# A change to a kernel

A Trainium2 kernel in raw Bass. Each change is traced through the code before it is run; then its result is given, and at the end why.

## The inputs

From the reference program:

~~~python
D_MODEL = 1024
BATCH = 1
SEQ = 128
DEPTH = 1
DEC_BATCH = 1
DEC_SEQ = 512
PAST_LEN = 256
GRID_W = 64
RET_HEADS = 4
RET_KD = D_MODEL // 8
RET_VD = D_MODEL // 4
RET_CHUNK = 128
DIFF_HEADS = 8
DIFF_HD = D_MODEL // 16
Q_BLOCK = 128
ROPE_BASE = 10000.0
N_GROUPS = 4
EXPERTS_PER_GROUP = 8
N_EXPERTS = N_GROUPS * EXPERTS_PER_GROUP
EXPERT_TOP_K = 2
EXPERT_FF = D_MODEL // 4
NORM_EPS = 1e-6
RET_QK_W = RET_HEADS * RET_KD
RET_V_W = RET_HEADS * RET_VD
DIFF_QK_W = DIFF_HEADS * 2 * DIFF_HD
DIFF_V_W = DIFF_HEADS * 2 * DIFF_HD
IN_WIDTHS = (RET_QK_W, RET_QK_W, RET_V_W, RET_V_W, DIFF_QK_W, DIFF_QK_W, DIFF_V_W, D_MODEL, D_MODEL)
IN_SPLITS = tuple(sum(IN_WIDTHS[:i + 1]) for i in range(len(IN_WIDTHS) - 1))
IN_W = sum(IN_WIDTHS)
kernel_name = 'hybrid_retention_diffattn_hmoe_diffusion_step'
F32 = jnp.float32
~~~

The reference program's inputs, by name, type and shape:

~~~text
x_prompt: float32 [1, 128, 1024]
x_sample: float32 [1, 512, 1024]
cache_diff_k: float32 [1, 1, 256, 8, 2, 64]
cache_diff_v: float32 [1, 1, 256, 8, 128]
state_ret_fwd: float32 [1, 1, 4, 128, 256]
state_ret_bwd: float32 [1, 1, 4, 128, 256]
c: float32 [1, 1024]
c_ctx: float32 [1024]
w_ada: float32 [1, 1024, 6144]
b_ada: float32 [1, 6144]
norm1_g: float32 [1, 1024]
norm2_g: float32 [1, 1024]
w_in: float32 [1, 1024, 8192]
ret_decay_fwd: float32 [1, 4]
ret_decay_bwd: float32 [1, 4]
ret_norm_g: float32 [1, 1024]
diff_lambda_q1: float32 [1, 64]
diff_lambda_k1: float32 [1, 64]
diff_lambda_q2: float32 [1, 64]
diff_lambda_k2: float32 [1, 64]
diff_subln_g: float32 [1, 128]
w_ret_o: float32 [1, 1024, 1024]
w_diff_o: float32 [1, 1024, 1024]
w_o: float32 [1, 1024, 1024]
router_group_w: float32 [1, 1024, 4]
router_group_b: float32 [1, 4]
router_expert_w: float32 [1, 1024, 32]
router_expert_b: float32 [1, 32]
moe_w_gate: float32 [1, 32, 1024, 256]
moe_w_up: float32 [1, 32, 1024, 256]
moe_w_down: float32 [1, 32, 256, 1024]
final_norm_g: float32 [1024]
~~~

## The kernel

This version passes the check below. Parts that the changes do not touch are left out, as marked.

~~~python
from contextlib import ExitStack
import numpy as np
import concourse.bass as bass
from concourse import mybir
F32 = mybir.dt.float32
F32R = mybir.dt.float32r
BF16 = mybir.dt.bfloat16
I32 = mybir.dt.int32
U32 = mybir.dt.uint32
ALU = mybir.AluOpType
ACT = mybir.ActivationFunctionType
AXX = mybir.AxisListType.X
P = 128
D = 1024
# ... lines 15 to 20 stand in the diff
AH, DH = 8, 64
CTX = 256
KEYS = 512 + CTX
GRP, EPG, NE, FF = 4, 8, 32, 256
# ... lines 25 to 32 left out
def host_constants():
# ... lines 34 to 53 left out
    at, off = 0, {}
# ... lines 55 to 72 left out
    at, roff = 0, {}
# ... lines 74 to 77 left out
def build(nc, a, o, coff, roff, nconst, nroute):
    ctx = ExitStack()
    with ctx:
# ... lines 81 to 90 left out
        def at(kb, n, kb_end=None):
            v = arena[:, int(kb * KB):int(kb * KB) + n]
            return v
        def split_at(name, kb, k, n, dt=F32R):
            return nc.alloc_sbuf_tensor_at(name, [P, k, n], dt, offset=arena_base + int(kb * 1024))
        def tiles(kb, t, n):
            return at(kb, t * n).rearrange("p (t n) -> p t n", t=t)
        setup_n = coff["ident"][0]
        const, const0 = sb("const", [P, nconst - setup_n]), at(20, setup_n)
        def C(k):
            lo, hi = coff[k]
            return const0[:, lo:hi] if lo < setup_n else const[:, lo - setup_n:hi - setup_n]
# ... lines 103 to 120 stand in the diff
        state_f, state_out = at(50, D), tiles(54, 2, D)
        rqT, rkT = at(62, N512), at(64, N512)
        qf, qb = at(66, N512), at(68, N512)
        sm, ks = at(70, N512), tiles(72, 2, N512)
        square_t = at(76, D)
        qT = [at(50 + 2.5 * i, N512 + P) for i in range(2)]
        kT = [at(58 + 3.5 * i, KEYS + P) for i in range(2)]
        probs = at(67, 2 * KEYS).rearrange("p (c n) -> p c n", c=2)
        mixed = at(73, KEYS)
        mixedT = [at(76 + 3 * i, KEYS) for i in range(2)]
        ada_place = [at(kb, 4 * N512) for kb in (178, 186, 138, 146, 118, 126, 158, 166)]
        ada_slot = lambda i: i if i < KC else i % 2
        ada_turn = lambda i: 1 if i < KC else (i - KC) // 2 + 2
        bias_rows, mod_rows = tiles(50, 3, N512), tiles(56, 3, N512)
        rows = at(62, P)
        rows_t = at(62.5, P)
        ccol = at(63, KC * 32).rearrange("p (k m) -> p k m", k=KC)
        lam_in = at(64, 4 * DH).rearrange("p (v n) -> p v n", v=4)
# ... lines 139 to 163 stand in the diff
            def __init__(self, kb, end):
                self.kb, self.end = kb, end
            def __call__(self, n, dt=F32):
                words = n if dt == F32 else n // 2
                v = at(self.kb, words)
                self.kb += -(-words // 8) / 32
                assert self.kb <= self.end, (self.kb, self.end)
# ... lines 171 to 177 stand in the diff
        e_top = early(NT)
# ... lines 179 to 188 stand in the diff
        hot_row = late(2 * NT * 3 * NE, BF16).rearrange("p (x v n) -> p x v n", v=3, n=NE)
        g_diff = by_tile(late(NT * GRP))
        e_max = late(2 * NT).rearrange("p (k t) -> p k t", k=2)
        g_sum, e_x, e_den = late(NT), late(NT), late(NT)
        rk_s, ob_s, qq, has, place_o = [late(2 * NT) for _ in range(5)]
        cnt, over_at, ov_f, to_f = late(NE), late(NE), late(OVER), late(PAIRS)
        pads = [late(NE + 16) for _ in range(3)]
        over, over_end = pads[0][:, 16:16 + NE], pads[1][:, 16:16 + NE]
        cmp_r = late(2 * NT * 9).rearrange("p (x m) -> p x m", m=9)
# ... lines 198 to 209 left out
        cols = sb("cols", [P, 25])
# ... lines 211 to 231 left out
        ps = ctx.enter_context(nc.psum_tensor("ps", [P, 8, N512], F32))
        B = lambda i: ps[:, i, :]
        psf = ps[:].rearrange("p b n -> p (b n)")
        score = [psf[:, (2 + 2 * c) * N512:(2 + 2 * c) * N512 + KEYS] for c in range(2)]
# ... lines 236 to 242 stand in the diff
        off = dict(rq=0, rk=512, rv0=1024, rv1=1536, rg0=2048, rg1=2560, dq0=3072, dq1=3584, dk0=4096,
                   dk1=4608, dv0=5120, dv1=5632, gr0=6144, gr1=6656, gd0=7168, gd1=7680)
        SECTIONS = ["rq", "rk", "rv0", "rv1", "dq0", "dk0", "dv0", "rg0", "rg1", "gr0", "gr1", "gd0", "gd1", "dq1", "dk1", "dv1",
                    "wr0", "wr1", "wd0", "wd1", "wo0", "wo1"]
# ... lines 247 to 252 stand in the diff
            else:
                m = {"wr": a["w_ret_o"], "wd": a["w_diff_o"], "wo": a["w_o"]}[s[:2]][0]
                c = 512 * int(s[2])
            return m[:, c + N256 * hh:c + N256 * (hh + 1)].rearrange("(k p) n -> p k n", p=P)
        plan = []
        dense = []
        def put_dense(*item):
            plan.append(("dense", len(dense)))
            dense.append(item)
        def emit(item):
            if item[0] in ("cv", "split"):
                plan.append(item)
            else:
                put_dense(*item)
# ... lines 267 to 275 stand in the diff
            return unit(s, 0) + unit(s, 1)
        def transposed(what, t):
            return [x for half in range(2) for x in (("T4", what, t, half), ("split", what, t, half))]
        def with_left(what, items):
            out = transposed(what, 0) + transposed(what, 1)
            for item in items:
                out.append(item)
                if item[0] == "mm" and item[2] + 2 < NT:
                    out += transposed(what, item[2] + 2)
            return out
# ... lines 286 to 288 left out
        for item in with_left("h", unit("rq", 0)) + unit("rq", 1) + [x for s in ("rk", "rv0", "rv1") for x in section(s)]:
# ... lines 290 to 308 left out
        for item in [x for s in ("dq0", "dk0", "dv0") for x in section(s)]:
# ... lines 310 to 315 left out
        for s, hh, half in (("rg0", 0, None), ("rg0", 1, None), ("rg1", 0, 0), ("rg1", 1, 1)):
            for item in unit(s, hh):
                emit(item)
                if half is not None and item[0] == "mm" and item[2]:
                    put_dense("T4", "o", item[2] - 1, half)
            if half is not None:
                put_dense("T4", "o", PT, half)
        def prep(h, i):
            put_dense("T4", "prep", h, i)
        steps = [(h, t) for h in range(AH) for t in range(NT)]
        def attention(half, work):
            for i in range(3):
# ... lines 328 to 338 stand in the diff
                if j:
                    plan.append(("AT", s - 1))
                for item in share[j]:
                    emit(item)
                if t in (1, 2, 3) and h in extra:
                    prep(*extra[h][t - 1])
                if j:
                    plan.append(("PV", s - 1))
                    if t == 0:
                        plan.append(("H", h - 1))
            plan.append(("AT", mine[-1]))
            plan.append(("PV", mine[-1]))
            plan.append(("H", 4 * half + 3))
        attention(0, [x for s in ("gr0", "gr1", "gd0", "gd1") for x in section(s)])
# ... lines 353 to 373 stand in the diff
        for t in range(NT):
            if t + 2 < NT:
                put_dense("mm", "wo1", t + 2, 0)
            if t:
                plan.append(("R", t - 1, 1))
            plan.append(("R", t, 0))
            put_dense("mm", "wo1", t, 1)
            plan.append(("L", t, 0))
# ... lines 382 to 387 left out
        where = {(item[:3] if item[0] == "mm" else item): n for n, item in enumerate(dense)}
        def final_engine(n):
            kind, what = dense[n][0], dense[n][1]
# ... lines 391 to 400 left out
        for item in dense:
# ... lines 402 to 404 left out
        for item in dense:
# ... lines 406 to 408 left out
        split_n = {x: n + 1 for n, x in enumerate(splits)}
        x1_done, x1_most, k = {}, {}, 0
        for item in dense:
# ... lines 412 to 415 left out
                    x1_most[item[2]] = k
        wr_items = [n for n, item in enumerate(dense) if item[0] == "mm" and item[1][:2] == "wr"]
        spill_at = {}
# ... lines 419 to 426 stand in the diff
        sc_before = 0
        order = {}
        in_bank = {}
        for e in plan:
# ... lines 431 to 447 left out
        rope_done, gate_done, merged = sem("rope_done"), sem("gate_done"), sem("merged")
# ... lines 449 to 453 left out
        tanh_done = sem("tanh_done")
        w_rounded, w_split, x_rounded, x_split = sem("w_rounded"), sem("w_split"), sem("x_rounded"), sem("x_split")
        st_gate, ld_gr, ld_gd = [sem(f"st_gate{i}") for i in range(4)], [sem(f"ld_gr{i}") for i in range(4)], sem("ld_gd")
# ... lines 457 to 471 left out
        (ov_free, ov_idx, ov_x, ov_w, ov_xt, ov_xr, ov_gu, ov_tanh, ov_half, ov_act, ov_aT, ov_ar, ov_dn, ov_y,
         ov_st) = (sem("ov_" + x) for x in ("free", "idx", "x", "w", "xt", "xr", "gu", "tanh", "half",
# ... lines 474 to 481 left out
        def wait_freed(eng, n):
            e, v = freed[n]
            eng.wait_ge(freed_a if e == "A" else freed_d, v)
        def free(ins, n):
            ins.then_inc(freed_a if freed[n][0] == "A" else freed_d, 1)
        @block.sync
        def _(sp):
# ... lines 489 to 502 left out
            def load_w(i):
                if i >= 2:
                    sp.wait_ge(pe_dense, end_of[i - 2] + 1)
                sp.dma_start(w_raw[i % 2], section_source(*UNITS[i])).then_inc(ld_w[i % 2], 16)
# ... lines 507 to 522 left out
            def mod_out():
                for r in (1, 2):
                    sp.wait_ge(ada_rows, r + 1)
                    for j in range(4):
                        c0 = (4 * r + j) * N512
                        sp.dma_start(mod_dram[:, c0:c0 + N512], mod_rows[32 * j:32 * j + 2, r, :]).then_inc(st_mod, 16)
# ... lines 529 to 539 left out
            def keys_out(half):
                c0 = N512 * half
                wait_freed(sp, where[("mm", f"dk{half}", PT)])
                sp.dma_start(o["out_k"][0, 0].rearrange("t h c d -> t (h c d)")[:, c0:c0 + N512], dk[:, PT, :]).then_inc(st_kv[half], 16)
            def values_out(half):
                c0 = N512 * half
# ... lines 546 to 562 stand in the diff
                sp.dma_start(ctx_v, a["cache_diff_v"][0, 0].rearrange("(t p) h d -> p t (h d)", p=P)[:, :, c0:c0 + N512]).then_inc(ld_ctx[half], 16)
            def residual():
                sp.wait_ge(pe_pv, 40)
                wait_freed(sp, wr_items[-1])
# ... lines 567 to 574 left out
            def load_gate_up(e, slot):
                for g, w in enumerate((a["moe_w_gate"], a["moe_w_up"])):
                    sp.dma_start(w_gu[slot][:, g, :, :], w[0, e].rearrange("(p k) f -> p k f", p=P)).then_inc(ld_gu[slot], 16)
            def load_down(e, slot):
                sp.dma_start(w_dn[slot], a["moe_w_down"][0, e].rearrange("(p k) n -> p k n", p=P)).then_inc(ld_dn[slot], 16)
# ... lines 580 to 582 left out
            for e in plan:
# ... lines 584 to 595 left out
                elif e[0] == "N" and e[1] < NT - 2:
                    t = e[1]
                    sp.wait_ge(h2_ready, t + 1)
                    sp.dma_start(h2_dram[t * P:(t + 1) * P, :], h2[t % 2]).then_inc(st_h2[t % 2], 16)
# ... lines 600 to 612 left out
                elif e[0] == "dense":
# ... lines 614 to 627 left out
                    if n == last_of["dv1"]:
                        for x in st_gate:
# ... lines 630 to 632 left out
                    elif n == last_of["wr1"]:
                        sp.wait_ge(pe_dense, n + 1)
                        sp.dma_start(gd_t, gates_dram[1]).then_inc(ld_gd, 16)
                    elif n == last_of["wo1"]:
# ... lines 637 to 643 stand in the diff
                            sp.dma_start(shift2[:, i, :], mod_dram[i, 3 * D:4 * D].partition_broadcast(P)).then_inc(ld_row2, 16)
            sp.wait_ge(pe_logits, NT)
            load_gate_up(5, 5)
            load_down(4, 4)
# ... lines 648 to 677 left out
            with sp.If(n_over > 0):
                with sp.Fori(0, OVER // 2) as j:
                    with sp.If(n_over > 2 * j):
                        sp.wait_ge(ov_free, j + 1)
                        for i in range(2):
                            e = sp.value_load(ov_exp[0:1, bass.ds(2 * j + i, 1)], min_val=0, max_val=NE - 1)
                            for g, w in enumerate((a["moe_w_gate"], a["moe_w_up"])):
                                sp.dma_start(w_gu[i][:, g, :, :], w[0, bass.ds(e, 1)].rearrange("o (p k) f -> p (o k) f", p=P)).then_inc(ov_w, 16)
                            sp.dma_start(w_dn[i], a["moe_w_down"][0, bass.ds(e, 1)].rearrange("o (p k) n -> p (o k) n", p=P)).then_inc(ov_w, 16)
# ... lines 687 to 704 left out
        def _(pe):
# ... lines 706 to 730 left out
            def dense_item(n):
                item = dense[n]
# ... lines 733 to 735 left out
                if item[0] == "mm":
                    _, s, t, hh = item
                    i = unit_at[(s, hh)]
                    if t == 0:
# ... lines 740 to 751 stand in the diff
                        h, i = t, half
                        c0 = P * (h % 4)
                        hf = h // 4
                        if i == 0:
                            pe.wait_ge(rope_done, rope_at[(f"dq{hf}", PT - 1)])
                            src = [dq[:, q, c0:c0 + P] for q in range(4)]
                        elif i == 1:
                            pe.wait_ge(rope_done, rope_at[(f"dk{hf}", PT - 1)])
                            src = [dk[:, q, c0:c0 + P] for q in range(4)]
                        else:
                            pe.wait_ge(ld_ctx[hf], 32)
                            wait_freed(pe, where[("mm", f"dk{hf}", PT)])
                            src = [ctx_k[:, 0, c0:c0 + P], ctx_k[:, 1, c0:c0 + P], dk[:, PT, c0:c0 + P], dq[:, PT, c0:c0 + P]]
                    else:
                        if what == "h":
                            pe.wait_ge(xn_ready, t + 1)
                            buf = xn
# ... lines 769 to 780 stand in the diff
                mm.then_inc(pe_dense, 1)
            def update(e):
                _, u, half, b = e
                dirn, t = UPDATES[u]
# ... lines 785 to 817 left out
            for e in plan:
# ... lines 819 to 877 left out
                elif e[0] == "S":
                    s = e[1]
                    h, t = steps[s]
                    if t == 0:
                        wait_freed(pe, where[("T4", "prep", h, 2)])
# ... lines 883 to 909 left out
                elif e[0] == "PV":
                    s = e[1]
                    h, t = steps[s]
                    c0 = P * (h % 4)
# ... lines 914 to 916 left out
                    if t == 0:
                        wait_freed(pe, where[("mm", f"dv{h // 4}", PT)])
# ... lines 919 to 1061 left out
        def _(act):
# ... lines 1063 to 1068 left out
            act.activation(rows_t[0:16, :], rows[0:16, :], ACT.Tanh, scale=0.5).then_inc(act_set, 1)
# ... lines 1070 to 1076 left out
            act.activation(dec_e[:], dec_n[:], ACT.Exp, scale=-1.0).then_inc(act_set, 1)
# ... lines 1078 to 1088 left out
            def scale_copy(dst, src, s, b=None):
                if b is None:
                    return act.activation(dst, src, ACT.Copy, scale=s)
                return act.activation(dst, src, ACT.Identity, scale=s, bias=b)
            def dense_item(n):
                item = dense[n]
                src = B(n % 2)
                if item[0] == "T4":
                    if freed[n][0] != "A":
                        return
                    _, what, t, half = item
                    act.wait_ge(pe_dense, n + 1)
                    if what == "prep":
                        h, i = t, half
                        if i == 0:
                            if h < 2:
                                act.wait_ge(dve_set, 8)
                            ins = act.copy(qT[h % 2][:, 0:N512], src)
                        elif i == 1:
                            ins = act.copy(kT[h % 2][:, 0:512], src)
                        else:
                            act.copy(kT[h % 2][:, 512:KEYS + P], src[:, 0:3 * P])
                            ins = act.copy(qT[h % 2][:, N512:N512 + P], src[:, 3 * P:4 * P])
                    else:
                        s = 1 if t == PT else 0
                        if what == "h":
# ... lines 1115 to 1132 stand in the diff
                kind = s[:2]
# ... lines 1134 to 1140 stand in the diff
                        act.wait_ge(pe_rt, NT)
# ... lines 1142 to 1148 stand in the diff
                    if v == 0:
                        act.wait_ge(gate_done, len(gate_at))
                    if v >= 4:
                        act.wait_ge(st_gate[v % 4], 16 * (v // 4))
                    free(act.activation(gate_t[:, v % 4, :], src, ACT.Tanh, scale=0.5), n)
                    return
                if kind == "dv" or kind == "dk":
                    if s[2] == "1" and t == PT:
                        act.wait_ge(st_kv[0], 16 * 2)
                if s == "dq0" and t == 0:
                    act.wait_ge(dve_set, 6)
                dst = {"rq": rq, "rk": rk, "rv": rv, "dq": dq, "dk": dk, "dv": dv}[kind]
# ... lines 1161 to 1169 stand in the diff
                elif e[0] == "split":
                    high_part(*e[1:])
                elif e[0] == "Q":
                    t = e[1]
# ... lines 1174 to 1188 left out
                elif e[0] == "cv":
                    i = e[1]
                    act.wait_ge(ld_w[i % 2], 16 * (i // 2 + 1))
                    act.copy(w_hi[i % 2][:], w_raw[i % 2]).then_inc(w_rounded, 1)
                elif e[0] == "RT":
# ... lines 1194 to 1203 left out
                    act.copy(rkT, B(3)).then_inc(rt_read, 1)
                elif e[0] == "O":
# ... lines 1206 to 1208 left out
                    act.copy(ret[:, e[1], N512:D], B(6)).then_inc(o_read, 1)
                elif e[0] == "S":
# ... lines 1211 to 1216 left out
                    for c in range(2):
                        act.activation(probs[:, c, 0:n], score[c][:, 0:n], ACT.Exp, bias=neg_mx[:, s % 2, c:c + 1],
                                       scale=DH ** -0.5, accum_out=den[:, s % 2, c:c + 1]).then_inc(exp_done, 1)
                elif e[0] == "AT":
                    s = e[1]
                    act.wait_ge(pe_at, s + 1)
                    if steps[s][1] < PT:
                        act.copy(mixedT[s % 2][:, 0:N512], B(6))
                        act.copy(mixedT[s % 2][:, N512:KEYS], B(7)[:, 0:CTX]).then_inc(at_read, 1)
                    else:
                        act.copy(mixedT[s % 2][:, 0:P], B(6)[:, 0:P]).then_inc(at_read, 1)
# ... lines 1228 to 1236 left out
            act.wait_ge(pe_dense, last_of["wo1"] + 1)
            act.copy(before_b, R("before"))
            act.copy(ones_b, R("ones")).then_inc(route_a, 1)
            for t in (NT - 2, NT - 1):
                act.wait_ge(h2_ready, t + 1)
                act.dma_start(h2_dram[t * P:(t + 1) * P, :], h2[t % 2]).then_inc(st_h2[t % 2], 16)
# ... lines 1243 to 1245 left out
            act.activation(hot_row[:, :, 1, :], hot_x, ACT.Copy, scale=R("place")).then_inc(route_a, 1)
# ... lines 1247 to 1253 left out
            def pair_gate(p, par):
                act.wait_ge(pe_gu, p + 1)
                act.activation(act_t[:, par, :], B(2 + par)[:, 0:FF], ACT.Tanh, scale=0.5).then_inc(gu_tanh, 1)
            def pair_hidden(p, par):
                act.wait_ge(pe_aT, p + 1)
                act.copy(act_aT[par], B(4)[:, 0:2 * P].rearrange("p (k n) -> p k n", k=2)).then_inc(aT_read, 1)
            def pair_rows(p, par, turn, first=False):
# ... lines 1261 to 1263 left out
                act.copy(y_out[:, par, 0:N512], B(5)).then_inc(y_a, 1)
            def whole(p, par, turn, first=False, last=False):
# ... lines 1266 to 1287 left out
            with act.If(n_over > 0):
                with act.Fori(0, OVER // 2) as j:
                    with act.If(n_over > 2 * j):
# ... lines 1291 to 1295 left out
                        act.activation(act_t[:, 0, :], B(2)[:, 0:FF], ACT.Tanh, scale=0.5).then_inc(ov_tanh, 1)
                        act.wait_ge(ov_aT, j + 1)
                        act.copy(act_aT[0], B(4)[:, 0:2 * P].rearrange("p (k n) -> p k n", k=2)).then_inc(ov_ar, 1)
                        act.wait_ge(ov_dn, j + 1)
                        act.copy(y_out[:, 0, 0:N512], B(5)).then_inc(ov_y, 1)
# ... lines 1301 to 1304 left out
            def scaled_out(t):
                act.wait_ge(fin_rstd, t + 1)
                act.wait_ge(fin_scaled, t + 1)
                act.activation(y2[:, t, :], y2[:, t, :], ACT.Copy, scale=rstd[:, t:t + 1]).then_inc(fin_ready, 1)
# ... lines 1309 to 1315 left out
        def _(dve):
# ... lines 1317 to 1371 left out
            def dense_item(n):
                item = dense[n]
                src = B(n % 2)
                if item[0] == "T4":
                    if freed[n][0] != "D":
                        return
                    _, what, t, half = item
                    dve.wait_ge(pe_dense, n + 1)
                    s = 1 if t == PT else 0
                    if what in ("h", "o"):
# ... lines 1382 to 1397 stand in the diff
                kind = s[:2]
                c0 = N512 * int(s[2]) if len(s) > 2 else 0
                if kind in ("dq", "dk") and t < PT and hh == 1:
                    wait_freed(dve, n)
                    x = (dq if kind == "dq" else dk)[:, t, :].rearrange("p (g a i f) -> p g a i f", g=8, a=2, i=2)
# ... lines 1403 to 1408 left out
                    for i in range(4):
                        ins = dve.tensor_tensor(tmp[i], x[:, :, :, i // 2, :], cs[i % 2], ALU.mult)
                    link(ins)
                    dve.tensor_tensor(x[:, :, :, 0, :], tmp[0], tmp[3], ALU.subtract)
                    ins = dve.tensor_tensor(x[:, :, :, 1, :], tmp[1], tmp[2], ALU.add)
                    ins.then_inc(rope_done, 1)
                elif kind == "rg":
                    u = gate_at[item[1:]]
                    c0 += N256 * hh
# ... lines 1418 to 1424 stand in the diff
                                      ALU.mult).then_inc(gate_done, 1)
# ... lines 1426 to 1447 stand in the diff
                    dve.wait_ge(ld_x1, 16 * NT)
                    dve.wait_ge(ld_g1, 32)
                    m = merge_t[:, n % 2, :]
                    if n_out[0]:
                        dve.wait_ge(x1_ready, n_out[0])
                    n_out[0] += 1
                    free(dve.tensor_tensor(m, src[:, 0:N256], g1_rows[:, 1 if t == PT else 0, c0:c0 + N256], ALU.mult), n)
                    wait_freed(dve, n)
# ... lines 1456 to 1464 stand in the diff
                    dve.wait_ge(ld_row2, 16 * 4)
                    for i in range(2):
                        ins = dve.scalar_tensor_tensor(out=scale2[:, i, :], in0=scale2[:, i, :], scalar=1.0, in1=n2_row,
# ... lines 1468 to 1475 left out
                dve.tensor_tensor(h2[t % 2], h2[t % 2], shift2[:, i, :], ALU.add).then_inc(h2_ready, 1)
# ... lines 1477 to 1479 left out
                for u in range(NT - 1) if t < PT else (t,):
                    ins = dve.scalar_tensor_tensor(out=logits[:, u, :], in0=logit_out(u), scalar=rstd[:, u:u + 1],
# ... lines 1482 to 1500 left out
            for e in plan:
# ... lines 1502 to 1513 left out
                elif e[0] == "cv":
                    i = e[1]
                    dve.wait_ge(w_rounded, i + 1)
                    dve.tensor_tensor(w_lo[i % 2][:], w_raw[i % 2], w_hi[i % 2][:].bitcast(F32), ALU.subtract).then_inc(w_split, 1)
# ... lines 1518 to 1520 left out
                elif e[0] == "U":
                    _, u, half, b = e
# ... lines 1523 to 1532 left out
                    else:
                        for i in range(2):
# ... lines 1535 to 1538 left out
                            ins = dve.scalar_tensor_tensor(out=new[:, h * RV:(h + 1) * RV], in0=old[:, h * RV:(h + 1) * RV],
# ... lines 1540 to 1604 left out
            dve.tensor_tensor(g_diff, lgrp, over_last(g_max, GRP), ALU.subtract).then_inc(route_d, 1)
# ... lines 1606 to 1621 left out
            dve.tensor_tensor(e_x, e_max[:, 1, :], e_max[:, 0, :], ALU.subtract).then_inc(route_d, 1)
# ... lines 1623 to 1625 left out
            for k in range(2):
                ins = dve.tensor_tensor(by_choice(prod, NE)[:, k, :, :], hot[:, k, :, :], rank, ALU.mult)
# ... lines 1628 to 1668 left out
            for v, value in enumerate((R("from_row"), R("to_row"), w_x)):
                ins = dve.tensor_tensor(by_block[:, :, v, :], own_block, over_last(value, OVER), ALU.mult)
# ... lines 1671 to 1684 left out
            def silu_up(src, par, wait, done, column):
                ins = dve.scalar_tensor_tensor(out=act_s[:, par, :], in0=act_t[:, par, :], scalar=1.0, in1=src[:, 0:FF],
# ... lines 1687 to 1745 left out
        def _(pool):
# ... lines 1747 to 1755 left out
            def keys(u):
# ... lines 1757 to 1761 left out
                wait_freed(pool, where[("mm", "rv1", PT)])
# ... lines 1763 to 1867 left out
~~~

## The check

Each version is built for the chip and then run in the instruction-level simulator with its race detector on. The run must end, and the outputs must be finite and agree with the reference within bounds. A version can fail by a data race, a semaphore race, a deadlock, NaN or inf, wrong values, a read of memory that it has not written, or a refusal by the build. The simulator fills memory that was never written with NaN and refuses most reads of bytes that still belong to an earlier tile.

## Change 1, to the kernel above

~~~diff
--- before.py
+++ after.py
@@ -15,6 +15,8 @@
 KC = D // P
 NT = 5
 PT = NT - 1
+TOK = NT * P
+TH = TOK // 2
 N512 = 512
 N256 = 256
 RH, RK, RV = 4, 128, 256
@@ -103,18 +105,21 @@
         dq, dk, dv = tiles(0, NT, N512), tiles(10, NT, N512), tiles(20, NT, N512)
         rq, rk = tiles(30, NT, N512), tiles(40, NT, N512)
         ctx_k, ctx_v = tiles(30, 2, N512), tiles(34, 2, N512)
-        gate_t, gate_p = tiles(38, 4, N256), tiles(42, 2, N256)
+        gate_t, gate_p = tiles(38, 4, TH), tiles(43, 2, N256)
         rope_t = tiles(82, 4, 256)
         w_raw = [split_at(f"w_loaded{i}", 86 + 16 * i, KC, N256, F32)[:] for i in range(2)]
         w_lo = [split_at(f"w_low{i}", 86 + 16 * i, KC, N256) for i in range(2)]
         w_hi = [split_at(f"w_high{i}", 94 + 16 * i, KC, N256) for i in range(2)]
+        cols_of = lambda kb: at(kb, KC * TOK).rearrange("p (k n) -> p k n", k=KC)
         left = {}
-        for kind, whole_kb, high_kb in (("h", 158, 118), ("o", 138, 118), ("od", 118, 178), ("m", 178, 138)):
-            left[kind] = (split_at(kind + "_whole", whole_kb, NT, D, F32), split_at(kind + "_high", high_kb, NT, D),
-                          split_at(kind + "_low", whole_kb, NT, D))
-        rv, gd_t = tiles(138, NT, D), tiles(138, NT, D)
+        for kind, whole_kb, high_kb in (("h", 158, 118), ("o", 138, 118)):
+            left[kind] = (split_at(kind + "_whole", whole_kb, KC, TOK, F32), split_at(kind + "_high", high_kb, KC, TOK),
+                          split_at(kind + "_low", whole_kb, KC, TOK))
+        merge = cols_of(158)
+        left["m"] = (merge, split_at("m_high", 138, KC, TOK), split_at("m_low", 158, KC, TOK))
+        left["od"] = (split_at("od_whole", 118, NT, D, F32), split_at("od_high", 178, NT, D), split_at("od_low", 118, NT, D))
+        rv, gd_t = tiles(138, NT, D), cols_of(138)
         xn = tiles(0, NT, D)
-        merge = tiles(158, NT, D)
         od = tiles(178, NT, D)
         states_b = tiles(178, 4, D)
         ret = tiles(178, NT, D)
@@ -139,25 +144,26 @@
         decay_e = at(65, 8 * P).rearrange("p (h n) -> p h n", h=8)
         x1 = tiles(0, NT, D)
         g1_rows = tiles(20, 2, D)
-        merge_t = tiles(76, 2, N256)
+        merge_t, gated = tiles(76, 2, N256), at(76, 3 * P)
         x1T = [at(118 + 4 * i, D).rearrange("p (k t) -> p k t", k=KC) for i in range(2)]
         x1_square = at(126, D)
         logits = at(134, NT * 36).rearrange("p (t n) -> p t n", t=NT)
         logit_bias = at(134.75, 2 * 36).rearrange("p (s n) -> p s n", s=2)
-        scale2, shift2 = tiles(162, 2, D), tiles(170, 2, D)
-        h2 = [at(158, D), at(80, D)]
+        scale2, shift2 = tiles(182, 2, D), tiles(190, 2, D)
+        h2 = [at(178, D), at(80, D)]
         n2_row = h2[1]
         assert nroute <= 2 * KB
         route = at(78, nroute)
         R = lambda k: route[:, roff[k][0]:roff[k][1]]
         rw = at(84, KC * 36).rearrange("p (k n) -> p k n", k=KC)
         rb = at(85.25, 36)
-        w_gu = [at(k, KC * 2 * FF).rearrange("p (g k f) -> p g k f", k=KC, g=2) for k in (28, 52, 86, 138, 162, 118)]
-        w_dn = [at(k, 2 * D).rearrange("p (k n) -> p k n", k=2) for k in (44, 68, 102, 110, 20, 154)]
-        xg, xgT = tiles(178, 2, D), [at(186 + 4 * i, D).rearrange("p (k n) -> p k n", k=KC) for i in range(2)]
+        w_gu = [at(k, KC * 2 * FF).rearrange("p (g k f) -> p g k f", k=KC, g=2) for k in (28, 52, 86, 138, 182, 118)]
+        w_dn = [at(k, 2 * D).rearrange("p (k n) -> p k n", k=2) for k in (44, 68, 102, 110, 20)]
+        w_dn.append(at(150, 2 * 6 * D).rearrange("p (k n) -> p k n", k=2)[:, :, D:2 * D])
+        xg, xgT = tiles(158, 2, D), [at(166 + 4 * i, D).rearrange("p (k n) -> p k n", k=KC) for i in range(2)]
         y_out = tiles(76, 2, D)
         act_t, act_s = tiles(134, 2, FF), tiles(136, 2, FF)
-        act_a, act_aT = tiles(194, 2, FF), [at(196 + i, 2 * P).rearrange("p (k n) -> p k n", k=2) for i in range(2)]
+        act_a, act_aT = tiles(174, 2, FF), [at(176 + i, 2 * P).rearrange("p (k n) -> p k n", k=2) for i in range(2)]
         g2_rows, fin_row = tiles(138, 2, D), at(146, D)
         y1, y2 = tiles(28, NT, D), tiles(86, NT, D)
         class Scratch:
@@ -171,7 +177,7 @@
                 return v if dt == F32 else v.bitcast(dt)
         by_choice = lambda v, n: v.rearrange("p (k t n) -> p k t n", k=2, t=NT)
         by_tile = lambda v: v.rearrange("p (t n) -> p t n", t=NT)
-        early = Scratch(178, 186)
+        early = Scratch(158, 166)
         g_max, g_top = early(NT), early(NT)
         g_eq, g_hot = by_tile(early(NT * GRP)), by_tile(early(NT * GRP))
         e_m, e_eq = by_tile(early(NT * NE)), by_tile(early(NT * NE))
@@ -179,10 +185,10 @@
         prod = early(2 * NT * NE)
         before_b, ones_b, any_b = early(P, BF16), early(P, BF16), early(NT * NE, BF16)
         tile_f = early(PAIRS)
-        first = Scratch(186, 190)
+        first = Scratch(166, 170)
         hot_rank_f = first(2 * NT * BLK).rearrange("p (x n) -> p x n", n=BLK)
         hot_w = first(2 * NT * NE).rearrange("p (x n) -> p x n", n=NE)
-        late = Scratch(190, 198)
+        late = Scratch(170, 178)
         hot_x = late(2 * NT * NE).rearrange("p (x n) -> p x n", n=NE)
         hot = hot_x.rearrange("p (k t) n -> p k t n", k=2)
         hot_rank = late(2 * NT * BLK, BF16).rearrange("p (x n) -> p x n", n=BLK)
@@ -236,7 +242,7 @@
         pv_out, pv_square = B(7)[:, CTX:CTX + P], B(7)[:, CTX + P:CTX + 2 * P]
         logit_out = lambda t: B(7 if t == PT else 2)[:, t * 36:(t + 1) * 36]
         h2_dram = nc.dram_tensor("h2_rows", [NT * P, D], F32).ap()
-        gates_dram = nc.dram_tensor("gates", [2, P, NT, D], F32).ap()
+        gates_dram = nc.dram_tensor("gates", [2, P, KC, TOK], F32).ap()
         y_dram = nc.dram_tensor("y_rows", [2 * NT * P, D], F32).ap()
         mod_dram = nc.dram_tensor("mod_rows_dram", [2, 6 * D], F32).ap()
         w_in = a["w_in"][0]
@@ -247,6 +253,11 @@
         UNITS = [(s, hh) for s in SECTIONS for hh in range(2)]
         unit_at = {u: i for i, u in enumerate(UNITS)}
         LEFT = lambda s: {"wr": "o", "wd": "od", "wo": "m"}.get(s[:2], "h")
+        BY_COLUMN = ("gr", "gd", "wr", "wd")
+        LAST = lambda s: 3 if s[:2] in BY_COLUMN else PT
+        def block_of(s, j, hh):
+            lo, n = ((0, 3 * P), (3 * P, 2 * P))[j % 2] if s[:2] == "wd" else (TH * (j % 2), TH)
+            return 4 * int(s[2]) + 2 * hh + j // 2, slice(lo, lo + n), n
         def section_source(s, hh):
             if s in off:
                 m, c = w_in, off[s]
@@ -267,9 +278,9 @@
         def unit(s, hh):
             out = []
             i = unit_at[(s, hh)]
-            for t in range(NT):
+            for t in range(LAST(s) + 1):
                 out.append(("mm", s, t, hh))
-                if t == 2 and i + 1 < len(UNITS):
+                if t == LAST(s) // 2 and i + 1 < len(UNITS):
                     out.append(("cv", i + 1))
             return out
         def section(s):
@@ -328,11 +339,12 @@
                 prep(4 * half, i)
             mine = [s for s in range(len(steps)) if steps[s][0] // 4 == half]
             extra = {4 * half + h: [(4 * half + h + 1, i) for i in range(3)] for h in range(3)}
-            products = sum(item[0] == "mm" for item in work)
+            weight = lambda item: 5 if item[0] == "mm" else 2 if item[0] == "T4" else 0
+            products = sum(weight(item) for item in work)
             share, k = [[] for _ in mine], 0
             for item in work:
-                k += item[0] == "mm"
-                share[max(k - 1, 0) * len(mine) // products].append(item)
+                share[min(max(k, 0) * len(mine) // products, len(mine) - 1)].append(item)
+                k += weight(item)
             for j, s in enumerate(mine):
                 h, t = steps[s]
                 plan.append(("S", s))
@@ -353,21 +365,30 @@
         for s in ["dq1", "dk1", "dv1"]:
             for item in section(s):
                 emit(item)
+        half_of = lambda what, t, half: [("T4", what, t, half), ("split", what, t, half)]
         split_o = lambda t: [("split", "o", t, half) for half in range(2)]
-        for item in split_o(0):
+        for t in range(3):
+            for item in split_o(t):
+                emit(item)
+        first = unit("wr0", 0)
+        first[1:1] = split_o(3) + split_o(4)
+        attention(1, first + unit("wr0", 1) + section("wr1") + [x for t in range(NT) for x in half_of("od", t, 0)])
+        plan.append(("att_end",))
+        opening = unit("wd0", 0)
+        opening[1:1] = half_of("od", 3, 1) + half_of("od", 4, 1)
+        m_piece = None
+        for item in [x for t in range(3) for x in half_of("od", t, 1)] + opening + unit("wd0", 1) + section("wd1"):
             emit(item)
-        first = []
-        for item in unit("wr0", 0):
-            first += [item] + (split_o(item[2] + 1) if item[0] == "mm" and item[2] + 1 < NT else [])
-        attention(1, first + unit("wr0", 1) + section("wr1"))
-        plan.append(("att_end",))
-        for n, item in enumerate(with_left("od", unit("wd0", 0)) + unit("wd0", 1) + section("wd1")):
-            emit(item)
-            if item[0] == "mm" and item[1:] in (("wd0", 1, 1), ("wd0", 2, 1), ("wd0", 3, 1), ("wd0", 4, 1)):
-                plan.append(("W", item[2] - 1))
-            if item == ("mm", "wd1", 2, 0):
-                plan.append(("LB",))
-        for item in with_left("m", unit("wo0", 0)) + unit("wo0", 1):
+            if item[0] == "mm":
+                if m_piece:
+                    emit(m_piece)
+                m_piece = ("split", "m", block_of(*item[1:])[0], item[2] % 2)
+                if item[1] == "wd0" and item[3] == 1:
+                    plan.append(("W", item[2]))
+                if item == ("mm", "wd1", 2, 0):
+                    plan.append(("LB",))
+        emit(m_piece)
+        for item in section("wo0"):
             emit(item)
         for item in (("mm", "wo1", 0, 0), ("mm", "wo1", 1, 0), ("cv", len(UNITS) - 1)):
             emit(item)
@@ -419,8 +440,26 @@
         for item in dense:
             if item[0] == "mm" and item[1][:2] in ("gr", "gd"):
                 spill_at[item[1:]] = len(spill_at)
-        last_of = {s: where[("mm", s, PT)] for s in SECTIONS}
-        unit_end = {n: unit_at[(item[1], item[3])] for n, item in enumerate(dense) if item[0] == "mm" and item[2] == PT}
+        last_of = {s: where[("mm", s, LAST(s))] for s in SECTIONS}
+        unit_end = {n: unit_at[(item[1], item[3])] for n, item in enumerate(dense) if item[0] == "mm" and item[2] == LAST(item[1])}
+        merged_at = {}
+        for item in dense:
+            if item[0] == "mm" and item[1][:2] == "wd":
+                merged_at[(block_of(*item[1:])[0], item[2] % 2)] = len(merged_at) + 1
+        def splits_needed(s, t):
+            if s == "rq":
+                return split_n[("h", t, 1)]
+            if s == "wo0":
+                return split_n[("m", KC - 1, 0 if t < 3 else 1)]
+            what, tiles_in = ("o" if s == "wr0" else "od"), (range(3) if t % 2 == 0 else range(NT))
+            return max(split_n[(what, u, half)] for u in tiles_in for half in range(2))
+        def piece(what, v, t, half):
+            if what == "m":
+                sl = (slice(0, 3 * P), slice(3 * P, TOK))[half]
+                return v[:, t, sl]
+            if what == "od":
+                return v[:, t, N512 * half:N512 * (half + 1)]
+            return v[:, 4 * half:4 * half + 4, t * P:(t + 1) * P]
         end_of = {i: n for n, i in unit_end.items()}
         n_u = {}
         u_before = 0
@@ -546,17 +585,17 @@
                 wait_freed(sp, where[("mm", f"dv{half}", PT)])
                 sp.dma_start(o["out_v"][0, 0].rearrange("t h d -> t (h d)")[:, c0:c0 + N512], dv[:, PT, :]).then_inc(st_kv[half], 16)
             def gate_out(n):
-                _, s, t, hh = dense[n]
+                _, s, j, hh = dense[n]
                 v = spill_at[dense[n][1:]]
-                c0 = N512 * int(s[2]) + N256 * hh
+                cb, sl, _ = block_of(s, j, hh)
                 wait_freed(sp, n)
-                sp.dma_start(gates_dram[0 if s[:2] == "gr" else 1, :, t, c0:c0 + N256], gate_t[:, v % 4, :]).then_inc(st_gate[v % 4], 16)
+                sp.dma_start(gates_dram[0 if s[:2] == "gr" else 1, :, cb, sl], gate_t[:, v % 4, :]).then_inc(st_gate[v % 4], 16)
             def load_gate(v):
-                _, s, t, hh = dense[wr_items[v]]
-                c0 = N512 * int(s[2]) + N256 * hh
+                _, s, j, hh = dense[wr_items[v]]
+                cb, sl, _ = block_of(s, j, hh)
                 if v >= 4:
                     wait_freed(sp, wr_items[v - 4])
-                sp.dma_start(gate_t[:, v % 4, :], gates_dram[0, :, t, c0:c0 + N256]).then_inc(ld_gr[v % 4], 16)
+                sp.dma_start(gate_t[:, v % 4, :], gates_dram[0, :, cb, sl]).then_inc(ld_gr[v % 4], 16)
             def load_ctx(half):
                 c0 = N512 * half
                 sp.dma_start(ctx_k, a["cache_diff_k"][0, 0].rearrange("(t p) h c d -> p t (h c d)", p=P)[:, :, c0:c0 + N512]).then_inc(ld_ctx[half], 16)
@@ -637,7 +676,7 @@
                         sp.wait_ge(pe_dense, n + 1)
                         load_expert(2, 2)
                         load_expert(3, 3)
-                    elif item == ("T4", "m", PT, 1):
+                    elif n == last_of["wd1"]:
                         sp.wait_ge(pe_dense, n + 1)
                         for i in range(2):
                             sp.dma_start(scale2[:, i, :], mod_dram[i, 4 * D:5 * D].partition_broadcast(P)).then_inc(ld_row2, 16)
@@ -740,12 +779,21 @@
                         pe.wait_ge(w_split, i + 1)
                     kind = LEFT(s)
                     if s in ("rq", "wr0", "wd0", "wo0") and hh == 0:
-                        pe.wait_ge(x_split, split_n[(kind, t, 1)])
+                        pe.wait_ge(x_split, splits_needed(s, t))
                     _, x_hi, x_lo = left[kind]
+                    _, sl, width = block_of(s, t, hh) if s[:2] in BY_COLUMN else (0, slice(t * P, (t + 1) * P), N256)
                     for k in range(KC):
-                        for j, (x, w) in enumerate(((x_hi, w_hi), (x_hi, w_lo), (x_lo, w_hi))):
-                            mm = pe.matmul(out[:, 0:N256], x[:, t, k * P:(k + 1) * P], w[i % 2][:, k, :],
-                                           start=(k == 0 and j == 0), stop=(k == KC - 1 and j == 2))
+                        for j, (x, w) in enumerate(((x_hi, w_hi), (x_lo, w_hi), (x_hi, w_lo))):
+                            if kind == "od":
+                                tokens = x[:, sl.start // P:sl.stop // P, k * P:(k + 1) * P]
+                            else:
+                                tokens = x[:, k, sl]
+                            if s[:2] in BY_COLUMN:
+                                fixed, moving = w[i % 2][:, k, (t // 2) * P:(t // 2 + 1) * P], tokens
+                            else:
+                                fixed, moving = tokens, w[i % 2][:, k, :]
+                            mm = pe.matmul(out[:, 0:width] if kind != "od" else out[:, 0:width].rearrange("p (t n) -> p t n", n=P),
+                                           fixed, moving, start=(k == 0 and j == 0), stop=(k == KC - 1 and j == 2))
                 else:
                     _, what, t, half = item
                     if what == "prep":
@@ -769,12 +817,9 @@
                         elif what == "o":
                             pe.wait_ge(gate_done, gate_at[(f"rg{half}", t, 1)])
                             buf = ret
-                        elif what == "od":
+                        else:
                             pe.wait_ge(od_scaled, 4 * (half + 1))
                             buf = od
-                        else:
-                            pe.wait_ge(merged, 3 * NT + t + 1)
-                            buf = merge
                         src = [buf[:, t, (4 * half + k) * P:(4 * half + k + 1) * P] for k in range(4)]
                     for k in range(4):
                         mm = pe.transpose(out[:, k * P:(k + 1) * P], src[k], ident)
@@ -1115,18 +1160,15 @@
                             act.wait_ge(dve_set, 7)
                             for k in range(4):
                                 kk = 4 * half + k
-                                ins = scale_copy(left["h"][0][:, t, kk * P:(kk + 1) * P], src[:, k * P:(k + 1) * P],
+                                ins = scale_copy(left["h"][0][:, kk, t * P:(t + 1) * P], src[:, k * P:(k + 1) * P],
                                                  mul1[:, kk, s:s + 1], modc[:, kk, s:s + 1])
                         elif what == "o":
                             for k in range(4):
                                 kk = 4 * half + k
-                                ins = scale_copy(left["o"][0][:, t, kk * P:(kk + 1) * P], src[:, k * P:(k + 1) * P], cols[:, 16 + kk:17 + kk])
-                        elif what == "od":
-                            if t == 0:
-                                wait_freed(act, where[("mm", "wr1", PT)])
+                                ins = scale_copy(left["o"][0][:, kk, t * P:(t + 1) * P], src[:, k * P:(k + 1) * P], cols[:, 16 + kk:17 + kk])
+                        else:
+                            wait_freed(act, last_of["wr1"])
                             ins = scale_copy(left["od"][0][:, t, N512 * half:N512 * (half + 1)], src, cols[:, 24:25])
-                        else:
-                            ins = scale_copy(left["m"][0][:, t, N512 * half:N512 * (half + 1)], src, 0.5)
                     free(ins, n)
                     return
                 _, s, t, hh = item
@@ -1134,7 +1176,7 @@
                 if kind in ("wr", "wd", "wo"):
                     return
                 act.wait_ge(pe_dense, n + 1)
-                src = src[:, 0:N256]
+                src = src[:, 0:TH if kind in ("gr", "gd") else N256]
                 if kind == "rg":
                     u = gate_at[item[1:]] - 1
                     if u == 0:
@@ -1142,7 +1184,7 @@
                         act.wait_ge(u_keys, len(UPDATES))
                     if u >= 2:
                         act.wait_ge(gate_done, u - 1)
-                    act.activation(gate_t[:, u % 2, :], src, ACT.Tanh, scale=0.5).then_inc(tanh_done, 1)
+                    act.activation(gate_t[:, u % 2, 0:N256], src, ACT.Tanh, scale=0.5).then_inc(tanh_done, 1)
                     return
                 if kind in ("gr", "gd"):
                     v = spill_at[item[1:]]
@@ -1161,9 +1203,13 @@
                 c0 = N256 * hh + (N512 * int(s[2]) if kind == "rv" else 0)
                 free(act.copy(dst[:, t, c0:c0 + N256], src), n)
             def high_part(what, t, half):
-                wait_freed(act, where[("T4", what, t, half)])
-                c = slice(N512 * half, N512 * (half + 1))
-                act.copy(left[what][1][:, t, c], left[what][0][:, t, c]).then_inc(x_rounded, 1)
+                whole, high = piece(what, left[what][0], t, half), piece(what, left[what][1], t, half)
+                if what == "m":
+                    act.wait_ge(merged, merged_at[(t, half)])
+                    scale_copy(high, whole, 0.5).then_inc(x_rounded, 1)
+                else:
+                    wait_freed(act, where[("T4", what, t, half)])
+                    act.copy(high, whole).then_inc(x_rounded, 1)
             for e in plan:
                 if e[0] == "dense":
                     dense_item(e[1])
@@ -1382,16 +1428,14 @@
                         for k in range(4):
                             kk = 4 * half + k
                             if what == "h":
-                                ins = dve.tensor_scalar(left["h"][0][:, t, kk * P:(kk + 1) * P], src[:, k * P:(k + 1) * P],
+                                ins = dve.tensor_scalar(left["h"][0][:, kk, t * P:(t + 1) * P], src[:, k * P:(k + 1) * P],
                                                         mul1[:, kk, s:s + 1], modc[:, kk, s:s + 1], ALU.mult, ALU.add)
                             else:
-                                ins = dve.tensor_scalar(left["o"][0][:, t, kk * P:(kk + 1) * P], src[:, k * P:(k + 1) * P],
+                                ins = dve.tensor_scalar(left["o"][0][:, kk, t * P:(t + 1) * P], src[:, k * P:(k + 1) * P],
                                                         cols[:, 16 + kk:17 + kk], None, ALU.mult)
                     else:
-                        if what == "od" and t == 0:
-                            wait_freed(dve, where[("mm", "wr1", PT)])
-                        ins = dve.tensor_scalar(left[what][0][:, t, N512 * half:N512 * (half + 1)], src,
-                                                cols[:, 24:25] if what == "od" else 0.5, None, ALU.mult)
+                        wait_freed(dve, last_of["wr1"])
+                        ins = dve.tensor_scalar(left["od"][0][:, t, N512 * half:N512 * (half + 1)], src, cols[:, 24:25], None, ALU.mult)
                     free(ins, n)
                     return
                 _, s, t, hh = item
@@ -1418,7 +1462,7 @@
                     dve.wait_ge(tanh_done, u)
                     if u == 1:
                         dve.wait_ge(o_normed, NT)
-                    free(dve.scalar_tensor_tensor(out=gate_p[:, u % 2, :], in0=gate_t[:, (u - 1) % 2, :], scalar=1.0,
+                    free(dve.scalar_tensor_tensor(out=gate_p[:, u % 2, :], in0=gate_t[:, (u - 1) % 2, 0:N256], scalar=1.0,
                                                   in1=src[:, 0:N256], op0=ALU.add, op1=ALU.mult), n)
                     wait_freed(dve, n)
                     dve.tensor_tensor(ret[:, t, c0:c0 + N256], ret[:, t, c0:c0 + N256], gate_p[:, u % 2, :],
@@ -1426,22 +1470,22 @@
                 elif kind == "wr":
                     dve.wait_ge(pe_dense, n + 1)
                     v = wr_items.index(n)
-                    c0 += N256 * hh
+                    cb, sl, _ = block_of(s, t, hh)
                     dve.wait_ge(ld_gr[v % 4], 16 * (v // 4 + 1))
-                    free(dve.scalar_tensor_tensor(out=merge[:, t, c0:c0 + N256], in0=gate_t[:, v % 4, :], scalar=1.0,
-                                                  in1=src[:, 0:N256], op0=ALU.add, op1=ALU.mult), n)
+                    free(dve.scalar_tensor_tensor(out=merge[:, cb, sl], in0=gate_t[:, v % 4, :], scalar=1.0,
+                                                  in1=src[:, 0:TH], op0=ALU.add, op1=ALU.mult), n)
                 elif kind == "wd":
-                    c0 += N256 * hh
+                    cb, sl, width = block_of(s, t, hh)
                     dve.wait_ge(pe_dense, n + 1)
                     dve.wait_ge(ld_gd, 16)
-                    m = merge_t[:, n % 2, :]
+                    m = gated[:, 0:width]
                     if n_merged[0]:
                         dve.wait_ge(merged, n_merged[0])
                     n_merged[0] += 1
-                    free(dve.scalar_tensor_tensor(out=m, in0=gd_t[:, t, c0:c0 + N256], scalar=1.0, in1=src[:, 0:N256],
+                    free(dve.scalar_tensor_tensor(out=m, in0=gd_t[:, cb, sl], scalar=1.0, in1=src[:, 0:width],
                                                   op0=ALU.add, op1=ALU.mult), n)
                     wait_freed(dve, n)
-                    dve.tensor_tensor(merge[:, t, c0:c0 + N256], merge[:, t, c0:c0 + N256], m, ALU.add).then_inc(merged, 1)
+                    dve.tensor_tensor(merge[:, cb, sl], merge[:, cb, sl], m, ALU.add).then_inc(merged, 1)
                 elif kind == "wo":
                     c0 += N256 * hh
                     dve.wait_ge(pe_dense, n + 1)
@@ -1456,9 +1500,12 @@
                     dve.tensor_tensor(x1[:, t, c0:c0 + N256], x1[:, t, c0:c0 + N256], m, ALU.add).then_inc(x1_ready, 1)
             def low_part(what, t, half):
                 dve.wait_ge(x_rounded, split_n[(what, t, half)])
-                c = slice(N512 * half, N512 * (half + 1))
-                whole, high, low = left[what]
-                dve.tensor_tensor(low[:, t, c], whole[:, t, c], high[:, t, c].bitcast(F32), ALU.subtract).then_inc(x_split, 1)
+                whole, high, low = (piece(what, v, t, half) for v in left[what])
+                if what == "m":
+                    dve.scalar_tensor_tensor(out=low, in0=whole, scalar=0.5, in1=high.bitcast(F32), op0=ALU.mult,
+                                             op1=ALU.subtract).then_inc(x_split, 1)
+                else:
+                    dve.tensor_tensor(low, whole, high.bitcast(F32), ALU.subtract).then_inc(x_split, 1)
             def router_input(t):
                 if t == 0:
                     dve.wait_ge(ld_route, 16 * 6)
~~~

### Trace

1. Hunks in order.
- Constants: `TOK` = 640, `TH` = 320.
- Layout: `gate_t` widens to 4×320 at 38, `gate_p` moves to 43. `left["h"]`, `left["o"]`, `merge`, `gd_t` become [P, KC, TOK]. `od` stays tile-major.
- `gated` is new at 76. `scale2`/`shift2`/`h2[0]` move to 182/190/178, `w_gu[4]` to 182, `xg`, `xgT`, `act_a`, `act_aT` and the scratches down 20 KiB; `w_dn[5]` is a strided view.
- `gates_dram` becomes [2, P, 8, 640]; `BY_COLUMN`, `LAST`, `block_of` are new.
- `unit`: 4 items for by-column sections; `cv` after `t == LAST(s) // 2`.
- `attention`: work is shared by weight.
- Plan: `od` half-0 transposes and splits move into `attention(1, …)`; `m` transposes go, `m` splits follow the `wd` products.
- `last_of`, `unit_end`, `merged_at`, `splits_needed`, `piece`.
- Sync: `gate_out`, `load_gate`, trigger of the `ld_row2` loads.
- TensorE: operands swap for by-column sections; the `merged` wait goes.
- ScalarE, VectorE: new indices; `high_part`, `low_part` handle `m`.

2. Space. `gate_t` is 1280 words, 38 to 43 KiB; `gate_p` 43 to 45, still over `rk` (40 to 50). 8×640×4 = 20480 bytes, equal to 5×1024×4, so `left` views keep their extents. `gated` is 1.5 KiB inside `merge_t`. `shift2` and `w_gu[4]` end at 198, where `late` ended before. For `w_dn[5]`, `at(150, 12288)` spans 150 to 198 with rows of 24 KiB; columns `D:2 * D` give 154 to 158 and 178 to 182, between `w_gu[3]` (138 to 154), `xg` (158) and `w_gu[4]` (182). The second piece is `h2[0]`; its load is in lines left out.

3. Shapes. `block_of("wd1", 3, 1)` gives cb = 4+2+1 = 7, slice 384:640, width 256; `("wd0", 0, 0)` gives cb 0, 0:384. Other sections take 0:320 and 320:640. The Trainium skill, page "PSUM — Partial Sum Buffer", limits one matmul output to 512 fp32 columns; 384 fits. For `od` the moving operand is [128, 3, 128] against an output [128, 3, 128]; `od_high[:, t, k*P:…]` holds feature block k of tile t, the right contraction. `gr` spills and `wr` loads use the same (cb, sl). `gd` spills cover all 640 columns of 8 blocks before `gd_t` is loaded whole. Indices agree.

4. Does each first product have its splits? `wr0` t=0 reads tokens 0:320, tiles 0 to 2, and waits for those; t=1 waits for all five, which `first[1:1]` places before it. `wd0` t=0 reads tiles 0 to 2, t=1 tiles 3 and 4. `wo0` t<3 waits `("m", 7, 0)`, tokens 0:384; `x_split` counts in VectorE order, so earlier pieces are covered. With `merged_at[(0,0)]` = 1 up to `(7,1)` = 16, `high_part` waits for the matching add, which replaces the removed `pe.wait_ge(merged, …)`. `m_high[:, cb, sl]` at 138 overwrites exactly `gd_t[:, cb, sl]`, read before that `merged` increment. The low part is 0.5·whole − high, keeping the old factor.

5. Placement in `attention(1)`. Weights: 16 products ×5 + 5 `T4` ×2 = 90, 20 steps. The last `wr1` item has k = 75, j = 1500//90 = 16. `("T4","od",0,0)` has k = 80, j = 17; its split and `T4` tile 1 have k = 82, j = 18; split 1, `T4` 2 have k = 84, j = 18; split 2, `T4` 3 have k = 86, j = 19; k = 88 gives 19; k = 90 is clamped to 19. So all five half-0 transposes and splits fall in steps j = 17 to 19, which are h = 7, t = 2, 3, 4. `pe.wait_ge(od_scaled, 4)` concerns heads 0 to 3, met in the first half. `wait_freed(act, last_of["wr1"])` names an item in step 16, earlier in the plan, so no cycle forms; it protects `o_high` at 118 from `od_whole`.

6. What does the early split overwrite? `od = tiles(178, NT, D)` and `od_high` is `split_at("od_high", 178, NT, D)`: the same bytes, the same layout. `act.copy(high, whole)` for half 0 writes `[:, t, 0:512]`, heads 0 to 3 of tile t, after `wait_freed(act, where[("T4", what, t, half)])`, which follows the transposes that read those bytes. Heads 4 to 7, by `4 * (half + 1)` and `buf[:, t, (4 * half + k) * P:…]`, lie in columns 512:1024. The ranges are disjoint per tile, which explains `od` staying tile-major. Closed by that wait and the column split; the `PV` and `H` writers are left out.

7. PSUM. The moved transposes use `B(n % 2)`; scores use banks 2 to 5, `AT` and `PV` banks 6 and 7. The wait at the head of TensorE's `dense_item` is left out. `prep` transposes interleave under the same `freed` scheme.

8. Earlier `cv`. For five-item units the trigger stays at t = 2. For by-column units it comes after t = 1. `cv` i+1 waits `ld_w`, issued after `pe_dense ≥ end_of[i-1] + 1`, so `w_hi[(i+1) % 2]` is free. The point in the plan where `load_w` is called is left out; `unit_end` uses `LAST`, so `end_of` is filled for all 44 units.

9. Spill slots. 8 units ×4 = 32 spills, 8 per slot where there were 10. ScalarE's `16 * (v // 4)` reaches 112 at v = 31. The line after `for x in st_gate:` is left out, so whether its count follows `len(spill_at)` is not visible. `ld_gr` waits reach 64 at v = 15, with four loads per slot.

10. The `ld_row2` loads, now at `last_of["wd1"]`. `scale2` (182 to 190) and `shift2` (190 to 198) overwrite `od_high`, whose last readers are the `wd1` products; `sp.wait_ge(pe_dense, n + 1)` follows them, and the Trainium skill, page "TensorE: Matmul & The Clock Gate", states that matmuls end in program order. ScalarE's writes of `od_high` precede those products through `x_rounded` and `x_split`. Does the new `elif` shadow another? `wr1`, `wo1`, `wd1` give different n. `h2[0]` at 178 is written in `router_input`, after `ld_row2` reaches 64, hence after the same products. The move keeps these buffers off `m_low` (158 to 178), still read by `wo1`.

11. `gated` and `merge_t`. One buffer serves every `wd` item: `dve.wait_ge(merged, n_merged[0])` precedes its write and `wait_freed(dve, n)` its read. The first `wo` write of `merge_t` follows `pe_dense`, behind `x_split` for `("m", 7, 0)`; `merge_t[:, 0/1]` overlaps `gated`, read last by add 16. In the plan, split (7,0) is emitted after product `wd1` t=3, so its `low_part` comes after add 16 on VectorE, and `low_part` (7,1) waits `x_rounded`, which waited `merged` ≥ 16, before any `wo` item. Ordered. `mixedT[0]` at 76 was last read in step 38's `PV`, before `wd0` on TensorE.

12. `("W", 0..3)` still gives four entries, and `LB` one. `early` at 158 overlaps `m_low`; ScalarE's writes follow `pe_dense ≥ last_of["wo1"] + 1`. VectorE's routing lines are left out.

13. Weighing. No printed line yields a fault. The riskiest new access is the `od_high` half-0 write during head 7, closed by `wait_freed(act, where[("T4", what, t, half)])` and disjoint columns. Remaining risk lies in unprinted counts (`st_gate`, `freed`, `w_dn[5]`'s load), where a deadlock or race is possible. The forecast is a pass.

Verdict before the run: it passes the check (chance of passing: 66 in 100).

### Result

The version passed the check. It also gave the right result on a Trainium2 chip.

## Why change 1 passed

A near version read memory that it had not written, or went out of bounds:

~~~text
RuntimeError: Attempt to read data for sbuf tensor m_whole_61 (id: 20) accessed memory that's potentially conflicting with
  - arena (line 89, 
~~~

From that version to this one:

~~~diff
--- before.py
+++ after.py
@@ -113,11 +113,12 @@
         cols_of = lambda kb: at(kb, KC * TOK).rearrange("p (k n) -> p k n", k=KC)
         left = {}
-        for kind, whole_kb, high_kb in (("h", 158, 118), ("o", 138, 118), ("m", 158, 138)):
+        for kind, whole_kb, high_kb in (("h", 158, 118), ("o", 138, 118)):
             left[kind] = (split_at(kind + "_whole", whole_kb, KC, TOK, F32), split_at(kind + "_high", high_kb, KC, TOK),
                           split_at(kind + "_low", whole_kb, KC, TOK))
+        merge = cols_of(158)
+        left["m"] = (merge, split_at("m_high", 138, KC, TOK), split_at("m_low", 158, KC, TOK))
         left["od"] = (split_at("od_whole", 118, NT, D, F32), split_at("od_high", 178, NT, D), split_at("od_low", 118, NT, D))
         rv, gd_t = tiles(138, NT, D), cols_of(138)
         xn = tiles(0, NT, D)
-        merge = cols_of(158)
         od = tiles(178, NT, D)
         states_b = tiles(178, 4, D)
~~~

The riskiest place is the name under which the merged sum is read. In the kernel before the change, `left["m"][0]` was a tensor of its own, filled by the evacuation of the `m` transposes, such as `scale_copy(left["m"][0][:, t, …], src, 0.5)`. The change removes those writers. VectorE now writes the sum only through `merge`, a view of `arena`: `out=merge[:, cb, sl]` for `wr`, then the `wd` add. `high_part` and `low_part` read `left[what][0]`.

The line that keeps it right is `left["m"] = (merge, split_at("m_high", 138, KC, TOK), split_at("m_low", 158, KC, TOK))`: writer and readers use one tensor, ordered by `act.wait_ge(merged, merged_at[(t, half)])` and `x_rounded`.

The near version kept `("m", 158, 138)` in the loop, so the readers used a separately allocated `m_whole` at 158 KiB that nothing wrote. The message names that pair, `m_whole_61` against `arena`. The instruction is not named; it is likely ScalarE's first `scale_copy(high, whole, 0.5)`. The rule comes from the message and the stated check, not from a skill page: most reads under one tensor of bytes last written under another are refused. `h`, `o` and `od` are written through their own `left[…][0]`.

Both names cover the same 20480 bytes per partition in the same layout, so a chip would likely have read the right values; not run.

The trace in hindsight. Steps 4, 6 and 10 carried the forecast by closing the ordering of the splits and the moved buffers. The trace missed the risk that the near version shows: step 4 checked the waits and bytes of the `m` split but never asked under which name `whole` is written, and step 13 ranked the `od_high` write as riskiest.

Steps 2, 6, 7, 8, 9 and 12 rested partly on left-out lines. The pass settles those doubts for the simulated run: the `st_gate` count, `freed`, and the load of `w_dn[5]`. The chip run gave the right result as well.

To carry over. When a change removes the copy that filled a separately allocated SBUF tensor and lets its readers take another buffer at the same offset, check that the readers use the very tensor name that the remaining writers use.
